# One hybrid layer: attention with sink, recurrent state mixing, gated feed-forward

A Trainium2 kernel in raw Bass, and a series of changes to it. Each change is traced through the code, then its result is given.

The kernel runs block 0, which adds a 64-column sample part to its 512 tokens, and then three more blocks in `Fori(1, NB)`. Each block streams 120 weight units through the two `raw` buffers; the Scalar engine makes the rounded part `wh`, the Vector engine the remainder `wl`, and the Tensor engine forms three products per plane in PSUM. Between the projections and the output matmuls, `pair_steps` runs once for the sample part in block 0 and once for each 128-token pair, sharing attention and the state recurrence among the Vector, Scalar, Pool and Tensor engines. Each engine's steps raise its own step semaphore by one, and `pr.at` turns a step name into the cumulative count that a reader waits for. Constants and initial state arrive by six loads counted on `ld`, and `settled` is called between many waits and the instructions behind them.

## The inputs

The reference program's inputs, by name, type and shape:

~~~text
x_prompt: float32 [1, 2048, 1024]
x_sample: float32 [1, 32, 1024]
cache_attn_k: float32 [1, 1, 128, 2, 64]
cache_attn_v: float32 [1, 1, 128, 2, 64]
state_rwkv: float32 [1, 1, 8, 64, 64]
state_shift: float32 [1, 1, 1, 1792]
norm1_g: float32 [1, 1024]
w_in: float32 [1, 1024, 4608]
attn_sinks: float32 [1, 8]
mu_shift: float32 [1, 1792]
w0: float32 [1, 512]
w2: float32 [1, 64, 512]
a0: float32 [1, 512]
a2: float32 [1, 64, 512]
g2: float32 [1, 128, 512]
k_k: float32 [1, 512]
k_a: float32 [1, 512]
r_k: float32 [1, 8, 64]
lnx_g: float32 [1, 512]
lnx_b: float32 [1, 512]
w_branch: float32 [1, 2, 512, 1024]
w_out: float32 [1, 1024, 1024]
norm2_g: float32 [1, 1024]
w_ffn_gate: float32 [1, 1024, 2816]
w_ffn_up: float32 [1, 1024, 2816]
w_ffn_down: float32 [1, 2816, 1024]
final_norm_g: float32 [1024]
~~~

## The kernel

This version passes the check below. Parts that the changes do not touch are left out, as marked.

~~~python
from contextlib import ExitStack
import concourse.bass as bass
from concourse import mybir
F32 = mybir.dt.float32
F32R = mybir.dt.float32r
ALU = mybir.AluOpType
ACT = mybir.ActivationFunctionType
AX = mybir.AxisListType.X
D = 1024
CH = 64
NSAMP = 32
KD = D // 128
DFF = 2816
NFF = DFF // 128
GROUPS = (8, 8, 6)
NRW = 14
NPL = 6 + NRW
BT = 512
NB = 4
MT = BT + CH
NPAIR = BT // 128
NTOK = CH + NB * BT
U_GA = NPL
U_BR = U_GA + KD
U_WO = U_BR + 2 * KD
U_F = [U_WO + KD + sum(2 * g + KD for g in GROUPS[:i]) for i in range(len(GROUPS))]
NU = U_F[-1] + 2 * GROUPS[-1] + KD
WU = KD * 128
SCALE = 64 ** -0.5
EXPM05 = 0.6065306597126334
LN2 = 0.6931471805599453
RMS_EPS = 1e-6
GN_EPS = 64e-5
C_MU, C_W0, C_A0, C_KK, C_KA, C_RK, C_LG, C_LB = 0, 14, 18, 22, 26, 30, 34, 38
C_N1, C_N2, C_NF, C_SINK, NCOL = 42, 50, 58, 66, 70
M_ID, M_ONE, M_HEAD, M_MEAN, M_LM, M_YD, M_XD, NMAT = 0, 1, 2, 3, 4, 5, 6, 7
NEG = -1e30
def steps(engine, sample):
    chs = (0,) if sample else (0, 1)
    def each(*names):
        return [f"{n}{c}" for c in chs for n in names]
    def by(*names):
        return [f"{n}{c}" for n in names for c in chs]
# ... lines 44 to 58 left out
    if engine == "G":
        s = ["qb", "kvb", "xs1", "xs2", "xs3", "kk", "cm", "kkn", "kt3"]
        return s + each("yoE", "yoO", "pt1") + ["lg", "lb", "ob", "gate"]
    s = ["s0", "vt0", "kn", "z", "a", "g", "ptr0", "pv0"] + ([] if sample else ["s1", "vt1", "ptr1", "pv1"]) + ["bo"]
    s += by("lm") + each("xv", "tok") + by("s1_", "s2_", "s3_", "s4_") + each("s5_", "lv") + by("s6_", "s7_", "s8_")
    return s + each("q0", "o1", "sa", "ds", "o2") + ["mean", "var"]
class Pair:
    def __init__(self, g, tok):
        self.sample = g is None
        self.tok, self.chs = tok, (0,) if self.sample else (0, 1)
        self.w = CH * len(self.chs)
        self.n = len(self.chs)
        self.names = {e: steps(e, self.sample) for e in "VAGT"}
        if self.sample:
            self.base = dict.fromkeys("VAGT", 0)
        else:
            self.base = {e: g * len(steps(e, False)) + len(steps(e, True)) for e in "VAGT"}
    def at(self, engine, name):
        return self.base[engine] + (self.names[engine].index(name) + 1)
    def all(self, engine):
        return self.base[engine] + len(self.names[engine])
class Order:
    def __init__(self, pair, engine):
        self.names, self.n = pair.names[engine], 0
    def __call__(self, name):
        assert self.names[self.n] == name, (self.names[self.n], name)
        self.n += 1
    def end(self):
        assert self.n == len(self.names), self.names[self.n]
def hybrid_layer(nc, x, w, col, mats, loras, kv_cache, st_in, shift_in,
                 y, st_s, st_p, shift_s, shift_p, kv_s, kv_p):
    with ExitStack() as ctx:
        def sem(name):
            return ctx.enter_context(nc.semaphore(name))
        cursor = [17 * 1024]
        def place(name, shape, dt=F32, at=None):
            size = 4
            for n in shape[1:]:
                size *= n
            if at is None:
                at = cursor[0]
                cursor[0] += (size + 31) // 32 * 32
            return nc.alloc_sbuf_tensor_at(name, shape, dt, offset=at), at
        def new(name, shape, dt=F32):
            return place(name, shape, dt)[0]
        PLANE = 4 * MT
# ... lines 105 to 137 left out
        bkk = new("bkk", [128, 8, 3, CH])
        at_lm = cursor[0]
        lm = [new(f"lm{c}", [128, 2, 4, 128]) for c in range(2)]
        tk = [new(f"tk{c}", [128, 4, 2, CH]) for c in range(2)]
        at_end = cursor[0]
        sv = [new(f"sv{c}", [128, 4, 2, CH]) for c in range(2)]
        yd, yo, xd, pt, zl = ([new(f"{n}{c}", [128, 4, CH]) for c in range(2)] for n in ("yd", "yo", "xd", "pt", "zl"))
        xy, xy4 = ([new(f"{n}{c}", [128, 2, 4, CH]) for c in range(2)] for n in ("xy", "xyb"))
        at_a = [at_lm]
        def attn(name, shape):
            t, a = place(name, shape, F32, at_a[0])
            size = 4
            for n in shape[1:]:
                size *= n
            at_a[0] = a + size
            assert at_a[0] <= at_end
            return t
        qb = attn("qb", [128, 4, 128])
        kvb = attn("kvb", [128, 2, CH + 128])
        sm = attn("sm", [128, 4, 128])
        ptk = attn("ptk", [128, 4, 128])
        vtk = attn("vtk", [128, 128])
        mxs = attn("mxs", [128, 4, 4])
        at_d = [at_s]
        def dense(name, shape, dt=F32):
            t, a = place(name, shape, dt, at_d[0])
            size = 4
            for n in shape[1:]:
                size *= n
            at_d[0] = a + size
            return t
        ath, atl, rwh, rwl = (dense(n, [128, 4, MT], F32R) for n in ("ath", "atl", "rwh", "rwl"))
        fh, _ = place("fh", [128, KD, MT], F32R, at_s)
        fl, _ = place("fl", [128, KD, MT], F32R, at_s + KD * PLANE)
        xres = dense("xres", [128, KD, MT])
        sq = [dense(f"sq{i}", [128, MT]) for i in range(2)]
        acc, rs, e1, e2 = (dense(n, [128, MT]) for n in ("acc", "rs", "e1", "e2"))
        cursor[0] = max(cursor[0], at_d[0])
        assert cursor[0] <= nc.sbuf_usable_end, cursor[0]
        PS = ctx.enter_context(nc.psum_tensor("PS", [128, 8, 512], F32))
        shift_sv = sem("shift_sv")
        ini = sem("ini")
        xin_ld = sem("xin_ld")
        xres_ld = sem("xres_ld")
        w_ld = [sem(f"w_ld{i}") for i in range(2)]
        hi_done, lo_done = sem("hi_done"), sem("lo_done")
        mm_done = sem("mm_done")
        bank_free = sem("bank_free")
        ga_exp, ga_done = sem("ga_exp"), sem("ga_done")
        gb_exp = sem("gb_exp")
        v_own = sem("v_own")
        rw = {"V": sem("dve_steps"), "A": sem("act_steps"), "G": sem("pool_steps"), "T": sem("pe_steps")}
        b_hi, b_lo = sem("b_hi"), sem("b_lo")
        m_sum, m_hi, m_lo = sem("m_sum"), sem("m_hi"), sem("m_lo")
        n1_sq, n1_sum, n1_ms, n1_rs = sem("n1_sq"), sem("n1_sum"), sem("n1_ms"), sem("n1_rs")
        n1_t, n1_hi, n1_lo = sem("n1_t"), sem("n1_hi"), sem("n1_lo")
        n2_sq, n2_sum, n2_ms, n2_rs = sem("n2_sq"), sem("n2_sum"), sem("n2_ms"), sem("n2_rs")
        n2_t, n2_hi, n2_lo = sem("n2_t"), sem("n2_hi"), sem("n2_lo")
        y_done, y_st = sem("y_done"), sem("y_st")
        f_exp, f_own, f_hi, f_lo = sem("f_exp"), sem("f_own"), sem("f_hi"), sem("f_lo")
        saved, lead = sem("saved"), sem("lead")
        s_reset = sem("s_reset")
        s_shift, s_sstate, s_out = sem("s_shift"), sem("s_sstate"), sem("s_out")
        ld = sem("ld")
        passed = sem("passed")
        LDALL = 16 * 6
        block = ctx.enter_context(nc.Block())
        def half(b0):
            return (2, MT // 2) if b0 else (1, BT)
        def view(ap, b0):
            h, n = half(b0)
            return ap.rearrange("p (h n) -> p h n", h=h)
        def psv(bank, b0):
            h, n = half(b0)
            return PS[:, bank:bank + h, 0:n]
        def T_(b0):
            return MT if b0 else BT
        def cv(c, n, width):
            return cst[:, c:c + n].unsqueeze(2).to_broadcast([128, n, width])
        def mrep(m, n, p0=0, p1=128, c0=0, c1=128):
            return mat[p0:p1, m, c0:c1].unsqueeze(1).to_broadcast([p1 - p0, n, c1 - c0])
        def mmd(u):
            return u + 3
        def free(u):
            return u + 3
        def summed(m, j):
            return m * (KD + 1) + (j + 2)
        def settled(eng):
            eng.sem_inc(passed, 1)
        def blocks(eng, body):
            body(eng, 0, True)
            with eng.Fori(1, NB) as b:
                body(eng, b, False)
        def ring(b, off, i=0):
            return b * NU + i * 2 + off
        def landed(b, off, i=0):
            return (b * (NU // 2) + i + (off // 2 + 1)) * 16
        @block.sync
        def _(sp):
            sp.dma_start(xin[:], x[:, :, 0:MT]).then_inc(xin_ld, 16)
            sp.dma_start(cst[:], col).then_inc(ld, 16)
            sp.dma_start(mat[:], mats).then_inc(ld, 16)
            sp.dma_start(lora[:], loras).then_inc(ld, 16)
            sp.dma_start(kvp[:, :, 0:CH], kv_cache[:, :, CH:2 * CH]).then_inc(ld, 16)
            sp.dma_start(st[:], st_in).then_inc(ld, 16)
            sp.dma_start(rws[:], shift_in).then_inc(ld, 16)
            sp.dma_start(kv_s[:, :, 0:128 - NSAMP], kv_cache[:, :, NSAMP:128]).then_inc(s_out, 16)
            def load_units(b, off, n):
                with sp.Fori(0, n // 2) as i:
                    for p in range(2):
                        sp.wait_ge(lo_done, ring(b, off + p - 1, i))
                        settled(sp)
                        sp.dma_start(raw[p][:], w[i * 2 + (off + p)]).then_inc(w_ld[p], 16)
            def body(sp, b, b0):
                if b0:
                    for p in range(2):
                        sp.dma_start(raw[p][:], w[p]).then_inc(w_ld[p], 16)
                    load_units(b, 2, NPL)
                    sp.wait_ge(bank_free, free(NPL - 1))
                    sp.wait_ge(shift_sv, 2)
                    sp.dma_start(shift_s, rws[:]).then_inc(s_shift, 16)
                    sp.dma_start(kv_s[:, :, 128 - NSAMP:128], kvp[:, :, CH:CH + NSAMP]).then_inc(s_out, 16)
                    sp.wait_ge(rw["V"], Pair(None, 0).at("V", "st20"))
                    sp.dma_start(st_s, st[:]).then_inc(s_sstate, 16)
                    load_units(b, NPL + 2, U_BR - NPL)
                else:
                    load_units(b, 0, U_BR + 2)
                sp.wait_ge(b_lo, b * 8 + 8)
                settled(sp)
                T = T_(b0)
                src = x[:, :, 0:MT] if b0 else x[:, :, bass.ds(b * BT + CH, BT)]
                sp.dma_start(xres[:, :, 0:T], src).then_inc(xres_ld, 16)
                load_units(b, U_BR + 2, U_F[0] - U_BR)
                sp.wait_ge(m_lo, b * KD + (KD + 1))
                settled(sp)
                sp.dma_start(xin[:, :, 0:BT], x[:, :, bass.ds(b * BT + MT, BT)]).then_inc(xin_ld, 16)
                load_units(b, U_F[0] + 2, NU - U_F[0] - 2)
            blocks(sp, body)
            sp.wait_ge(lo_done, NB * NU - 1)
            sp.dma_start(raw[0][:], w[0]).then_inc(w_ld[0], 16)
            sp.wait_ge(rw["V"], Pair(NB * NPAIR - 1, 0).all("V"))
            sp.dma_start(st_p, st[:]).then_inc(s_out, 16)
            sp.wait_ge(saved, 2 * NB)
            sp.dma_start(shift_p, rws[:]).then_inc(s_out, 16)
            sp.dma_start(kv_p, kvs[:]).then_inc(s_out, 16)
            sp.wait_ge(s_out, 16 * 5)
            sp.wait_ge(s_shift, 16)
            sp.wait_ge(s_sstate, 16)
            sp.wait_ge(y_st, 16 * KD * NB)
        def half_rows(par):
            return slice(64 * par, 64 * par + 64)
        @block.tensor
        def _(pe):
            def unit(b, b0, off, i, mh_, ml_, bank, back, planes=range(KD), k0=0, planes_lo=None, wait_k=None):
                u, p = ring(b, off, i), off % 2
                pe.wait_ge(hi_done, u + 1)
                pe.wait_ge(lo_done, u + 1)
                pe.wait_ge(bank_free, u + (3 - back))
                h, n = half(b0)
                for k in planes:
                    if wait_k:
                        pe.wait_ge(*wait_k(k))
                    cols = slice(128 * k, 128 * k + 128)
                    for a, (wt, mv) in enumerate(((wh[p], mh_), (wh[p], ml_), (wl[p], mh_))):
                        for f in range(h):
                            mm = pe.matmul(PS[:, bank + f, 0:n], wt[:, cols], mv[:, k - k0, f * n:f * n + n],
                                           start=(k == k0 and a == 0), stop=(k == planes[-1] and a == 2))
                return mm
            def norm_sum(b0, s, bank):
                h, n = half(b0)
                for f in range(h):
                    mm = pe.matmul(PS[:, bank + f, 0:n], mat[:, M_ONE], s[:, f * n:f * n + n], start=True, stop=True)
                return mm
            def pair_steps(b, b0, pr, i):
                step = Order(pr, "T")
                V, A, G = rw["V"], rw["A"], rw["G"]
                done = rw["T"]
                W, n = pr.w, pr.n
                def flat(t):
                    return t[:].rearrange("p a w -> p (a w)")[:, 0:4 * W]
                xsf = xs[:].rearrange("p a w -> p (a w)")
                def xsl(plane, a=0, z=None):
                    return xsf[:, plane * W + a:plane * W + (W if z is None else z)]
                def filler(f):
                    unit(b, b0, U_GA + f, i, hh, hl, 0, 1).then_inc(mm_done, 1)
                def scores(c):
                    if c == 0:
                        pe.wait_ge(G, pr.at("G", "kvb"))
                        pe.wait_ge(bank_free, b * NU + free(NPL - 1))
                        if not pr.sample:
                            pe.wait_ge(V, pr.base["V"])
                            pe.wait_ge(A, pr.base["A"])
                    else:
                        pe.wait_ge(A, pr.at("A", "ptr0"))
                    settled(pe)
                    for j in range(4):
                        for kv in range(2):
                            r = half_rows(kv)
                            mm = pe.matmul(PS[r, 2, 128 * j:128 * j + 128], qb[r, j, CH * c:CH * c + CH],
                                           kvb[r, 0, CH * c:CH * c + 128], start=True, stop=True)
                    step(f"s{c}")
                    mm.then_inc(done, 1)
                    if c:
# ... lines 341 to 385 left out
                for c in pr.chs:
                    pe.wait_ge(G, pr.at("G", "kt3"))
                    pe.wait_ge(V, pr.at("V", "bv"))
                    if c == 1:
# ... lines 390 to 399 left out
                def tiles(bank, col, lhs, rhs, turn=False):
                    for j in range(4):
                        for par in range(2):
                            src = half_rows(1 - par if turn else par)
                            mm = pe.matmul(PS[half_rows(par), bank, col + CH * j:col + CH * j + CH],
                                           lhs(src, j, par), rhs(src, j, par), start=True, stop=True)
                    return mm
                def of(t):
                    return lambda r, j, par: t[r, j, :]
                def part(t, k):
                    return lambda r, j, par: t[r, k, j, :]
# ... lines 411 to 527 left out
            def body(pe, b, b0):
                with pe.Fori(0, NPL // 2) as i:
                    for p in range(2):
                        wk = (lambda k: (n1_lo, b * KD + (k + 1))) if p == 0 else None
                        unit(b, b0, p, i, hh, hl, 2 * p, 2, wait_k=wk).then_inc(mm_done, 1)
                if b0:
                    pair_steps(b, b0, Pair(None, 0), None)
                with pe.Fori(0, NPAIR) as i:
                    pair_steps(b, b0, Pair(b * NPAIR + i, i * 128 + (CH if b0 else 0)), i)
                for e in "AV":
                    pe.wait_ge(rw[e], Pair(b * NPAIR + (NPAIR - 1), 0).all(e))
                settled(pe)
                with pe.Fori(0, KD) as d:
                    unit(b, b0, U_BR, d, hh, hl, 2, 2).then_inc(mm_done, 1)
                    unit(b, b0, U_BR + 1, d, ath, atl, 4, 2, range(4),
                         wait_k=lambda k: (b_lo, b * 8 + (k + 1)))
                    unit(b, b0, U_BR + 1, d, rwh, rwl, 6, 2, range(4, 8), 4,
                         wait_k=lambda k: (b_lo, b * 8 + (k + 1))).then_inc(mm_done, 1)
                with pe.Fori(0, KD // 2) as i:
                    for p in range(2):
                        unit(b, b0, U_WO + p, i, mh, ml, 2 * p, 2,
                             wait_k=lambda k: (m_lo, b * KD + (k + 2))).then_inc(mm_done, 1)
                pe.wait_ge(n2_sum, summed(b * 2, KD))
                settled(pe)
                norm_sum(b0, acc, 4).then_inc(n2_ms, 1)
                for s, g in enumerate(GROUPS):
                    with pe.Fori(0, g) as i:
                        for p in range(2):
                            wk = (lambda k: (n2_lo, b * KD + (k + 1))) if p == 0 and s == 0 else None
                            unit(b, b0, U_F[s] + p, i, hh, hl, 2 * p, 2, wait_k=wk).then_inc(mm_done, 1)
                    pe.wait_ge(f_lo, b * NFF + (sum(GROUPS[:s + 1]) + 1))
                    settled(pe)
                    with pe.Fori(0, KD // 2) as i:
                        for p in range(2):
                            unit(b, b0, U_F[s] + 2 * g + p, i, fh, fl, 2 * p, 2, range(g)).then_inc(mm_done, 1)
                    if s == 1:
                        pe.wait_ge(n1_sum, b * (KD + 1) + 2 * (KD + 1))
                        settled(pe)
                        norm_sum(False, nsum, 4).then_inc(n1_ms, 1)
                pe.wait_ge(n2_sum, summed(b * 2 + 1, KD))
                settled(pe)
                norm_sum(b0, acc, 6).then_inc(n2_ms, 1)
            pe.wait_ge(ld, LDALL)
            pe.wait_ge(n1_sum, KD + 1)
            norm_sum(True, nsum, 4).then_inc(n1_ms, 1)
            pe.matmul(PS[:, 6, 0:2], mat[:, M_ONE], mat[:, M_ONE, 0:2], start=True, stop=True).then_inc(mm_done, 2)
            blocks(pe, body)
        @block.scalar
        def _(act):
            def split(b, off, i, first=False):
                u, p = ring(b, off, i), off % 2
                act.wait_ge(w_ld[p], landed(b, off, i))
                if not isinstance(u, int) or u >= 2:
                    act.wait_ge(mm_done, mmd(u - 2) if isinstance(u, int) else u + 1)
                act.activation(wh[p][:], raw[p][:], ACT.Copy).then_inc(hi_done, 1)
            def squares(T, src, out, sem_sq, sem_sum, count):
                if not isinstance(count, int) or count > 0:
                    act.wait_ge(sem_sum, count)
                settled(act)
                act.activation(out[:, 0:T], src, ACT.Square).then_inc(sem_sq, 1)
            def rstd(T, b0, bank, out, sem_ms, ms, sem_rs, rsn):
                act.wait_ge(sem_ms, ms)
                act.activation(view(out[:, 0:T], b0), psv(bank, b0), ACT.Ln, bias=bias[:, 0:1],
                               scale=1.0 / D).then_inc(sem_rs, 1)
                act.wait_ge(sem_rs, rsn + 1)
                act.activation(out[:, 0:T], out[:, 0:T], ACT.Exp, scale=-0.5).then_inc(sem_rs, 1)
            def pair_steps(b, b0, pr, i):
                step = Order(pr, "A")
                V, A, G, Tn = rw["V"], rw["A"], rw["G"], rw["T"]
                W, n = pr.w, pr.n
                def v4(t):
                    return t[:].rearrange("p a w -> p (a w)")[:, 0:4 * W]
                xsf = xs[:].rearrange("p a w -> p (a w)")
                def go(name, out, in_, func, **kw):
                    step(name)
                    act.activation(out, in_, func, **kw).then_inc(A, 1)
                def gates_exp(f):
                    act.wait_ge(mm_done, mmd(ring(b, U_GA + f, i)))
                    settled(act)
                    act.activation(view(ga[:, i * 2 + f, 0:T_(b0)], b0), psv(0, b0), ACT.Exp,
                                   scale=-1.0).then_inc(ga_exp, 1)
                def soft(c):
                    act.wait_ge(Tn, pr.at("T", f"vt{c}"))
                    go(f"vt{c}", vtk[:], PS[:, 3, 0:128], ACT.Copy)
                    act.wait_ge(V, pr.at("V", f"sub{c}"))
                    go(f"ex{c}", sm[:], sm[:], ACT.Exp)
                    act.wait_ge(V, pr.at("V", f"sk{c}"))
                    go(f"es{c}", mxs[:, 1, :], mxs[:, 1, :], ACT.Exp)
                def weigh(c):
                    act.wait_ge(Tn, pr.at("T", f"ptr{c}"))
                    go(f"ptr{c}", ptk[:].rearrange("p a w -> p (a w)"), PS[:, 2, :], ACT.Copy)
                    act.wait_ge(Tn, pr.at("T", f"pv{c}"))
                    settled(act)
                    go(f"at{c}", q[:, :, bass.ds(pr.tok + CH * c, CH)] if not pr.sample else q[:, :, 0:CH],
                       PS[:, 3, 0:256].rearrange("p (a w) -> p a w", a=4), ACT.Copy)
# ... lines 623 to 653 left out
                def flat2(t):
                    return t[:].rearrange("p k a w -> p (k a w)")
                def fl(t):
                    return t[:].rearrange("p a w -> p (a w)")
                def copies(name, st_, out, bank, width):
                    for c in pr.chs:
                        act.wait_ge(Tn, pr.at("T", f"{st_}{c}"))
                        go(f"{name}{c}", out(c), PS[:, bank + 2 * c, 0:width], ACT.Copy)
# ... lines 662 to 680 left out
            def body(act, b, b0):
                T = T_(b0)
# ... lines 683 to 730 left out
                        act.wait_ge(bank_free, free(ring(b, U_F[s] + 1, i)))
                        settled(act)
                        act.activation(fh[:, i, 0:T], acc[:, 0:T], ACT.Copy).then_inc(f_hi, 1)
                    with act.Fori(0, KD // 2) as i:
                        for p in range(2):
                            off = U_F[s] + 2 * g + p
                            split(b, off + 1, i)
                            if s == 1:
                                act.wait_ge(xin_ld, b * 16 + 32)
                                squares(BT, xin[:, i * 2 + p, 0:BT], nt[p], n1_sq, n1_sum,
                                        b * (KD + 1) + i * 2 + (p + KD + 1))
                            if s == 2:
                                act.wait_ge(n1_t, b * KD + i * 2 + (p + KD + 1))
                                settled(act)
                                act.activation(hh[:, i * 2 + p, 0:BT], nt[p][:, 0:BT], ACT.Copy).then_inc(n1_hi, 1)
                                act.wait_ge(bank_free, free(ring(b, off, i)))
                                squares(T, xres[:, i * 2 + p, 0:T], sq[p], n2_sq, n2_sum,
                                        summed(b * 2 + 1, i * 2 + (p - 1)))
                    if s == 1:
                        rstd(BT, False, 4, nrs, n1_ms, b + 2, n1_rs, b * 2 + 2)
                rstd(T, b0, 6, rs, n2_ms, b * 2 + 2, n2_rs, b * 4 + 2)
                for d in range(KD):
                    act.wait_ge(y_done, b * KD + (d + 1))
                    settled(act)
                    dst = y[:, d, 0:MT] if b0 else y[:, d, bass.ds(b * BT + CH, BT)]
                    act.dma_start(dst, xres[:, d, 0:T]).then_inc(y_st, 16)
            act.preload_act_table_set("natural_log_exp_and_others")
            act.wait_ge(ld, LDALL)
            act.wait_ge(ini, 3)
            for d in range(KD):
                act.wait_ge(xin_ld, 16)
                squares(MT, xin[:, d, :], nt[d % 2], n1_sq, n1_sum, d)
            rstd(MT, True, 4, nrs, n1_ms, 1, n1_rs, 0)
            split(0, 0, 0)
            for d in range(KD):
                act.wait_ge(n1_t, d + 1)
                act.activation(hh[:, d, :], nt[d % 2][:], ACT.Copy).then_inc(n1_hi, 1)
            blocks(act, body)
        @block.gpsimd
        def _(pool):
            def pair_steps(b, b0, pr, i):
                step = Order(pr, "G")
                V, A, G, Tn = rw["V"], rw["A"], rw["G"], rw["T"]
                W, n = pr.w, pr.n
                def own(name):
                    pool.wait_ge(G, pr.at("G", name))
                    settled(pool)
                def v4(t):
                    return t[:].rearrange("p a w -> p (a w)")[:, 0:4 * W].rearrange("p (a w) -> p a w", a=4)
                xsv = xs[:].rearrange("p a w -> p (a w)")[:, 0:NRW * W].rearrange("p (a w) -> p a w", a=NRW)
                def tt_(name, out, a, bb_, op):
                    step(name)
                    pool.tensor_tensor(out, a, bb_, op).then_inc(G, 1)
                def cols(t, off, width):
                    return t[:, :, off:off + width] if pr.sample else t[:, :, bass.ds(pr.tok + off, width)]
                if not pr.sample:
                    for e in "VAGT":
                        pool.wait_ge(rw[e], pr.base[e])
                settled(pool)
                step("qb")
                pool.tensor_copy(qb[:, :, 0:W], cols(q, 0, W)).then_inc(G, 1)
                step("kvb")
                pool.tensor_copy(kvb[:, :, 0:CH + W], cols(kvp, 0, CH + W)).then_inc(G, 1)
                tt_("xs1", xsv, cols(rwp, 0, W), cols(rwp, 1, W), ALU.subtract)
                own("xs1")
                tt_("xs2", xsv, xsv, cv(C_MU, NRW, W), ALU.mult)
                own("xs2")
                tt_("xs3", xsv, xsv, cols(rwp, 1, W), ALU.add)
                own("xs3")
                tt_("kk", v4(kk), xsv[:, 4:8], cv(C_KK, 4, W), ALU.mult)
                pool.wait_ge(V, pr.at("V", "scan"))
                settled(pool)
                tt_("cm", v4(zz), v4(cc), v4(zz), ALU.subtract)
                pool.wait_ge(A, pr.at("A", "n3"))
                settled(pool)
                tt_("kkn", v4(kk), v4(kk), v4(pp), ALU.mult)
                pool.wait_ge(V, pr.at("V", "ktl"))
                settled(pool)
                step("kt3")
                pool.tensor_copy(bkk[:, 0:4 * n, 2, :], bkk[:, 0:4 * n, 0, :]).then_inc(G, 1)
                for c in pr.chs:
                    for par, name in enumerate(("E", "O")):
                        r = half_rows(par)
                        own(("kt3" if c == 0 else "pt10") if par == 0 else f"yoE{c}")
                        pool.wait_ge(V, pr.at("V", f"lm{name}{c}"))
                        settled(pool)
                        tt_(f"yo{name}{c}", yo[c][r], lm[c][r, par, :, CH:128], mrep(M_YD, 4, 64 * par, 64 * par + 64, 64, 128),
                            ALU.mult)
                    pool.wait_ge(V, pr.at("V", f"ydO{c}"))
                    own(f"yoO{c}")
                    tt_(f"pt1{c}", pt[c][:], yd[c][:], mrep(M_XD, 4, c0=64, c1=128), ALU.add)
                pool.wait_ge(V, pr.at("V", "on"))
                settled(pool)
                tt_("lg", v4(ip), v4(ip), cv(C_LG, 4, W), ALU.mult)
                own("lg")
                tt_("lb", v4(ip), v4(ip), cv(C_LB, 4, W), ALU.add)
                own("lb")
                tt_("ob", v4(ip), v4(ip), v4(kt), ALU.add)
                own("ob")
                tt_("gate", cols(rwp[:, 0:4], 0, W), v4(ip), v4(gg), ALU.mult)
                step.end()
            def body(pool, b, b0):
                T = T_(b0)
                pool.wait_ge(bank_free, b * NU + free(NPL - 1))
                if b0:
                    pool.tensor_copy(rwp[:, :, 0:1], rws[:]).then_inc(shift_sv, 1)
                    pool.wait_ge(shift_sv, 1)
                    pool.tensor_copy(rws[:], rwp[:, :, NSAMP:NSAMP + 1]).then_inc(shift_sv, 1)
                    pair_steps(b, b0, Pair(None, 0), None)
                    pool.wait_ge(s_shift, 16)
                else:
                    pool.wait_ge(y_st, b * (16 * KD))
                    pool.wait_ge(saved, b * 2)
                    settled(pool)
                    pool.tensor_copy(kvp[:, :, 0:CH], kvs[:, :, CH:2 * CH]).then_inc(lead, 1)
                    pool.tensor_copy(rwp[:, :, 0:1], rws[:]).then_inc(lead, 1)
                    pool.wait_ge(lead, b * 2)
                    settled(pool)
                with pool.Fori(0, NPAIR) as i:
                    pair_steps(b, b0, Pair(b * NPAIR + i, i * 128 + (CH if b0 else 0)), i)
                pool.tensor_copy(kvs[:], kvp[:, :, CH + T - 128:CH + T]).then_inc(saved, 1)
                pool.tensor_copy(rws[:], rwp[:, :, T:T + 1]).then_inc(saved, 1)
                for j in range(8):
                    dst, hi, src = (atl, ath, q) if j < 4 else (rwl, rwh, rwp)
                    pool.wait_ge(b_hi, b * 8 + (j + 1))
                    settled(pool)
                    pool.tensor_tensor(dst[:, j % 4, 0:T], src[:, j % 4, 0:T], hi[:, j % 4, 0:T],
                                       ALU.subtract).then_inc(b_lo, 1)
                with pool.Fori(0, KD) as d:
                    pool.wait_ge(m_hi, b * KD + d + 1)
                    settled(pool)
                    pool.tensor_tensor(ml[:, d, 0:T], acc[:, 0:T], mh[:, d, 0:T], ALU.subtract).then_inc(m_lo, 1)
                for d in range(KD):
                    pool.wait_ge(n2_hi, b * KD + (d + 1))
                    settled(pool)
                    pool.tensor_tensor(hl[:, d, 0:T], sq[d % 2][:, 0:T], hh[:, d, 0:T],
                                       ALU.subtract).then_inc(n2_lo, 1)
                for s, g in enumerate(GROUPS):
                    with pool.Fori(0, g) as i:
                        pool.wait_ge(f_hi, b * NFF + i + (sum(GROUPS[:s]) + 1))
                        settled(pool)
                        pool.tensor_tensor(fl[:, i, 0:T], acc[:, 0:T], fh[:, i, 0:T], ALU.subtract).then_inc(f_lo, 1)
                with pool.Fori(0, KD // 2) as i:
                    for p in range(2):
                        pool.wait_ge(n1_hi, b * KD + i * 2 + (p + KD + 1))
                        settled(pool)
                        pool.tensor_tensor(hl[:, i * 2 + p, 0:BT], nt[p][:, 0:BT], hh[:, i * 2 + p, 0:BT],
                                           ALU.subtract).then_inc(n1_lo, 1)
            pool.wait_ge(ld, LDALL)
            pool.memset(scratch[:, 0:1], 0.0).then_inc(m_lo, 1)
            pool.memset(scratch[:, 1:2], 0.0).then_inc(f_lo, 1)
            for d in range(KD):
                pool.wait_ge(n1_hi, d + 1)
                pool.tensor_tensor(hl[:, d, :], nt[d % 2][:], hh[:, d, :], ALU.subtract).then_inc(n1_lo, 1)
            blocks(pool, body)
        @block.vector
        def _(dve):
            def split(b, off, i):
                u, p = ring(b, off, i), off % 2
                dve.wait_ge(hi_done, u + 1)
                dve.tensor_tensor(wl[p][:], raw[p][:], wh[p][:], ALU.subtract).then_inc(lo_done, 1)
            def clear(s, sem_sum, wait):
                dve.wait_ge(*wait)
                dve.memset(s[:], 0.0).then_inc(sem_sum, 1)
            def add_sq(T, s, src, sem_sq, nth, sem_sum, count):
                dve.wait_ge(sem_sq, nth)
                dve.wait_ge(sem_sum, count)
                dve.tensor_tensor(s[:, 0:T], s[:, 0:T], src[:, 0:T], ALU.add).then_inc(sem_sum, 1)
            def scaled(T, out, src, c, d, r):
                return dve.scalar_tensor_tensor(out=out, in0=src, scalar=cst[:, c + d:c + d + 1],
                                                in1=r[:, 0:T], op0=ALU.mult, op1=ALU.mult)
            def pair_steps(b, b0, pr, i):
                step = Order(pr, "V")
                V, A, G, Tn = rw["V"], rw["A"], rw["G"], rw["T"]
                W, n = pr.w, pr.n
                def own(name):
                    dve.wait_ge(V, pr.at("V", name))
                def v4(t):
                    return t[:].rearrange("p a w -> p (a w)")[:, 0:4 * W].rearrange("p (a w) -> p a w", a=4)
                def v8(t):
                    return t[:].rearrange("p a w -> p (a w)")[:, 0:4 * W].rearrange("p (a w) -> p a w", w=CH)
                def fl(t):
                    return t[:].rearrange("p a w -> p (a w)")[:, 0:4 * W]
                xsf = xs[:].rearrange("p a w -> p (a w)")
                def xp(plane):
                    return xsf[:, plane * W:(plane + 4) * W]
                def ps(bank):
                    return PS[:, bank, 0:4 * W]
                def tt_(name, out, a, bb_, op):
                    step(name)
                    dve.tensor_tensor(out, a, bb_, op).then_inc(V, 1)
                def ts_(name, out, a, s1, s2, op0, op1=None):
                    step(name)
                    (dve.tensor_scalar(out, a, s1, s2, op0, op1) if op1 else
                     dve.tensor_scalar(out, a, s1, None, op0)).then_inc(V, 1)
                def rc_(name, out, a):
                    step(name)
                    dve.reciprocal(out, a).then_inc(V, 1)
                def stt_(name, out, a, s, bb_, op0, op1):
                    step(name)
                    dve.scalar_tensor_tensor(out=out, in0=a, scalar=s, in1=bb_, op0=op0, op1=op1).then_inc(V, 1)
                def q4(bank, width):
                    return PS[:, bank, 0:4 * width].rearrange("p (a w) -> p a w", a=4)
                def gates_recip(f):
                    u = ring(b, U_GA + f, i)
                    g_ = ga[:, i * 2 + f, 0:T_(b0)]
                    dve.wait_ge(ga_exp, b * KD + i * 2 + (f + 1))
                    settled(dve)
                    dve.tensor_scalar(g_, g_, 1.0, None, ALU.add).then_inc(bank_free, 1)
                    dve.wait_ge(bank_free, free(u))
                    settled(dve)
                    dve.reciprocal(g_, g_).then_inc(ga_done, 1)
# ... lines 943 to 1036 left out
                def q8(bank, r=slice(0, 128), c0=0, width=CH):
                    return PS[r, bank, c0:c0 + 4 * width].rearrange("p (a w) -> p a w", a=4)
# ... lines 1039 to 1053 left out
                def grow(name, st_, bank, first=None):
                    for c in pr.chs:
                        dve.wait_ge(Tn, pr.at("T", f"{st_}{c}"))
                        tt_(f"{name}{c}", pt[c][:], pt[c][:], q8(bank + 2 * c), ALU.add)
# ... lines 1058 to 1088 left out
            def body(dve, b, b0):
                T = T_(b0)
# ... lines 1091 to 1127 left out
                def residual(off, i, p):
                    split(b, off + 1, i)
                    dve.wait_ge(mm_done, mmd(ring(b, off, i)))
                    dve.wait_ge(xres_ld, b * 16 + 16)
                    settled(dve)
                    xr = xres[:, i * 2 + p, 0:T]
                    dve.tensor_tensor(view(xr, b0), view(xr, b0), psv(2 * p, b0), ALU.add).then_inc(bank_free, 1)
# ... lines 1135 to 1211 left out
def kernel(**inputs):
# ... lines 1213 to 1217 left out
    def planes(m):
        return m.reshape(m.shape[0], -1, 128).transpose(2, 1, 0)
# ... lines 1220 to 1245 left out
    def cols(v):
        return v.reshape(-1, 128).T
# ... lines 1248 to 1263 left out
    def kv_in(m):
        return m.reshape(128, 128).T
# ... lines 1266 to 1275 left out
    args = [nc.dram_tensor(n, v.shape, F32, kind="ExternalInput").ap() for n, v in arrays.items()]
    args += [nc.dram_tensor(n, s_, F32, kind="ExternalOutput").ap() for n, s_ in outs.items()]
# ... lines 1278 to 1280 left out
    def kv_out(m, which):
        return m[:, which].T.reshape(1, 1, 128, 2, 64)
    def state_out(m):
        return m.reshape(2, 64, 4, 64).transpose(2, 0, 3, 1).reshape(1, 1, 8, 64, 64)
    def shift_out(m):
        return m[:, :, 0].T.reshape(1, 1, 1, NRW * 128)
# ... lines 1287 to 1290 left out
~~~

## The check

Each version is built for the chip and then run in the instruction-level simulator with its race detector on. The run must end, and the outputs must be finite and agree with the reference within bounds. A version can fail by a data race (a PSUM bank conflict among them), a semaphore race, a deadlock, NaN or inf, wrong values, a read of memory that it has not written, or a refusal by the build. The simulator fills memory that was never written with NaN and refuses most reads of bytes that still belong to an earlier tile.

## Change 1, to the kernel above

~~~diff
--- before.py
+++ after.py
@@ -199,7 +199,6 @@
         s_reset = sem("s_reset")
         s_shift, s_sstate, s_out = sem("s_shift"), sem("s_sstate"), sem("s_out")
         ld = sem("ld")
-        passed = sem("passed")
         LDALL = 16 * 6
         block = ctx.enter_context(nc.Block())
         def half(b0):
@@ -223,7 +222,7 @@
         def summed(m, j):
             return m * (KD + 1) + (j + 2)
         def settled(eng):
-            eng.sem_inc(passed, 1)
+            eng.wait_ge(ld, LDALL)
         def blocks(eng, body):
             body(eng, 0, True)
             with eng.Fori(1, NB) as b:
@@ -845,7 +844,6 @@
                     pool.tensor_copy(kvp[:, :, 0:CH], kvs[:, :, CH:2 * CH]).then_inc(lead, 1)
                     pool.tensor_copy(rwp[:, :, 0:1], rws[:]).then_inc(lead, 1)
                     pool.wait_ge(lead, b * 2)
-                    settled(pool)
                 with pool.Fori(0, NPAIR) as i:
                     pair_steps(b, b0, Pair(b * NPAIR + i, i * 128 + (CH if b0 else 0)), i)
                 pool.tensor_copy(kvs[:], kvp[:, :, CH + T - 128:CH + T]).then_inc(saved, 1)
~~~

The change removes `passed`, makes `settled` wait for `ld` to reach `LDALL`, and drops the `settled(pool)` call after the wait on `lead`. Two things are to be checked: whether `ld` reaches `LDALL` without depending on any engine stopped in `settled`, and whether the wait on `lead` still orders the copies into `kvp` and `rwp` before the reads in `pair_steps`.

Six loads raise `ld` by 16 each: `cst`, `mat`, `lora`, `kvp[:, :, 0:CH]`, `st` and `rws`, together 96, which is `LDALL`. The sync engine issues all six at the top of its stream, before `blocks(sp, body)`, and its first `settled(sp)` stands later, in `load_units`. No wait precedes the loads. The Trainium skill's "DMA: Bandwidth & Descriptors" states that DMA engines do not wait on semaphores, so 96 is reached whichever engine stands in `settled`. The wait asks for the whole sum, so no early part of one load can stand in for another.

In blocks 1 to 3 the Pool's two copies into `kvp` and `rwp` each raise `lead` by one on completion. The wait `b * 2` asks for 2, 4 and 6, every increment issued so far. It precedes `Fori(0, NPAIR)` in the Pool's stream, so `kvb`, which reads `kvp` columns 0 to 191 for the first pair, and `xs1`, which reads `rwp` from column 0, are issued only after both copies finished. The Tensor engine's `scores(0)` waits for `kvb` in turn.

Verdict: it passes the check.

Result: the version passed the check.

## Change 2, to the kernel above

~~~diff
--- before.py
+++ after.py
@@ -223,7 +223,7 @@
         def summed(m, j):
             return m * (KD + 1) + (j + 2)
         def settled(eng):
-            eng.sem_inc(passed, 1)
+            eng.wait_ge(ld, LDALL)
         def blocks(eng, body):
             body(eng, 0, True)
             with eng.Fori(1, NB) as b:
~~~

The change makes `settled` wait for `ld` to reach `LDALL` instead of incrementing `passed`, which stays allocated but unused. Two things are to be checked: whether the waits before each `settled` call still hold back the instruction that follows when another wait stands between them, and whether all six loads that raise `ld` are issued before any `settled` call on which they could depend.

In blocks 1 to 3 the Pool waits for `y_st` at `b * (16 * KD)`, then for `saved` at `b * 2`, then calls `settled(pool)`, then copies `kvs` into `kvp` and `rws` into `rwp`. With `b` = 1 the counts are 128 and 2. Its stream passes these waits one after another, and the copy comes behind all three. Once `saved` has shown 2, both saving copies of block 0 are finished, and they stay finished while the Pool stands at `ld`. A further condition can only delay the copy, never release it early.

Delay is harmless if `ld` always arrives. The loads of `cst`, `mat`, `lora`, `kvp`, `st` and `rws` add 16 each, 96 in all, equal to `LDALL`. The sync engine issues them before `blocks(sp, body)` with no wait in front; its first `settled(sp)` is inside `load_units`, called from `body`. Their completion needs no compute engine, so no circle can form. The Tensor, Scalar and Pool streams also wait for the same 96 before entering `blocks`, so their `settled` calls there pass at once. The unused `passed` is named by no wait in `settled`.

Verdict: it passes the check.

Result: the version passed the check.

## Change 3, on top of change 1

~~~diff
--- before.py
+++ after.py
@@ -175,6 +175,7 @@
         cursor[0] = max(cursor[0], at_d[0])
         assert cursor[0] <= nc.sbuf_usable_end, cursor[0]
         PS = ctx.enter_context(nc.psum_tensor("PS", [128, 8, 512], F32))
+        ld = sem("ld")
         shift_sv = sem("shift_sv")
         ini = sem("ini")
         xin_ld = sem("xin_ld")
@@ -198,7 +199,6 @@
         saved, lead = sem("saved"), sem("lead")
         s_reset = sem("s_reset")
         s_shift, s_sstate, s_out = sem("s_shift"), sem("s_sstate"), sem("s_out")
-        ld = sem("ld")
         LDALL = 16 * 6
         block = ctx.enter_context(nc.Block())
         def half(b0):
@@ -296,6 +296,7 @@
                 for k in planes:
                     if wait_k:
                         pe.wait_ge(*wait_k(k))
+                    settled(pe)
                     cols = slice(128 * k, 128 * k + 128)
                     for a, (wt, mv) in enumerate(((wh[p], mh_), (wh[p], ml_), (wl[p], mh_))):
                         for f in range(h):
@@ -810,13 +811,12 @@
                 for c in pr.chs:
                     for par, name in enumerate(("E", "O")):
                         r = half_rows(par)
-                        own(("kt3" if c == 0 else "pt10") if par == 0 else f"yoE{c}")
                         pool.wait_ge(V, pr.at("V", f"lm{name}{c}"))
                         settled(pool)
                         tt_(f"yo{name}{c}", yo[c][r], lm[c][r, par, :, CH:128], mrep(M_YD, 4, 64 * par, 64 * par + 64, 64, 128),
                             ALU.mult)
                     pool.wait_ge(V, pr.at("V", f"ydO{c}"))
-                    own(f"yoO{c}")
+                    settled(pool)
                     tt_(f"pt1{c}", pt[c][:], yd[c][:], mrep(M_XD, 4, c0=64, c1=128), ALU.add)
                 pool.wait_ge(V, pr.at("V", "on"))
                 settled(pool)
~~~

The change allocates `ld` first, calls `settled(pe)` for every plane in `unit`, and removes the Pool's own-step waits before `yoE`, `yoO` and `pt1`. Two things are to be checked: whether those Pool steps touch no bytes that a preceding unfinished Pool step writes or reads in conflict, and whether every wait on `pool_steps` still implies that the step it names has finished.

In the sample pair `yoE0`, `yoO0` and `pt10` write the lower half of `yo[0]`, its upper half, and `pt[0]`. They read `lm[0]`, `yd[0]` and `mat`, which none of the three writes, so no written byte conflicts. Their reads take different columns of `mat` but share partitions: `yoO0` takes `mat` on partitions 64 to 127 and `pt10` takes it on all 128. In the version it starts from, `settled(pool)` waits only for `ld` at 96, already met at the Pool's start, and `ydO0` counts `dve_steps`. The last Pool wait on `pool_steps` is `own("xs3")`, for 5; `yoO0` is step 11.

Q7 cores take rows from an instruction's first partition and are not held together between instructions. Core 0 reads 64–79 for `yoO0`; core 4, with no rows there, goes on to `pt10` and reads 64–79 too. Two cores can then read one slice at once.

Each step still raises `pool_steps` once, on completion, so the counts are not what breaks. A second fault, `yoO1` issued without a wait for `pt10`, needs chunk 1; the sample pair has only chunk 0 and runs first.

Verdict: it fails with a data race.

Result: the version failed with a data race.

~~~text
RaceCondition: Serialization hazard (Pool instruction with Q7 core 0 reading SBUF partitions 64-79 then Pool instruction with Q7 core 4 reading SBUF partitions 64-79): the earlier instruction is Pool instruction #28 and engine Pool is only synchronized with Pool instructions through #26 when the current instruction issues; two Q7 cores both reading, or both writing, the same 16 SBUF partitions at the same time can corrupt data and hang the Pool engine (seen on trn2 hardware). Make the Pool engine wait for the earlier instruction's completion before it issues the current one.
Earlier instruction:
[cut]
~~~

## Change 4, to the kernel above

~~~diff
--- before.py
+++ after.py
@@ -297,6 +297,7 @@
                 for k in planes:
                     if wait_k:
                         pe.wait_ge(*wait_k(k))
+                    settled(pe)
                     cols = slice(128 * k, 128 * k + 128)
                     for a, (wt, mv) in enumerate(((wh[p], mh_), (wh[p], ml_), (wl[p], mh_))):
                         for f in range(h):
@@ -811,7 +812,6 @@
                 for c in pr.chs:
                     for par, name in enumerate(("E", "O")):
                         r = half_rows(par)
-                        own(("kt3" if c == 0 else "pt10") if par == 0 else f"yoE{c}")
                         pool.wait_ge(V, pr.at("V", f"lm{name}{c}"))
                         settled(pool)
                         tt_(f"yo{name}{c}", yo[c][r], lm[c][r, par, :, CH:128], mrep(M_YD, 4, 64 * par, 64 * par + 64, 64, 128),
@@ -845,7 +845,6 @@
                     pool.tensor_copy(kvp[:, :, 0:CH], kvs[:, :, CH:2 * CH]).then_inc(lead, 1)
                     pool.tensor_copy(rwp[:, :, 0:1], rws[:]).then_inc(lead, 1)
                     pool.wait_ge(lead, b * 2)
-                    settled(pool)
                 with pool.Fori(0, NPAIR) as i:
                     pair_steps(b, b0, Pair(b * NPAIR + i, i * 128 + (CH if b0 else 0)), i)
                 pool.tensor_copy(kvs[:], kvp[:, :, CH + T - 128:CH + T]).then_inc(saved, 1)
~~~

The change adds `settled(pe)` for every plane in `unit`, removes the `own` wait before the `yoE` and `yoO` steps, and drops `settled(pool)` after the wait on `lead`. Two things are to be checked: whether the `yo` steps are independent of the Pool steps just before them, and whether `passed`, with the added increments over all blocks, stays within a semaphore's range.

In the first token pair of block 0, `chs` is (0, 1) and the base of `pool_steps` is 16, the sample pair's step count. `yoO0` is count 27, `pt10` 28, `yoE1` 29 and `yoO1` 30. `pt10` reads `yd[0]` and `mat` and writes `pt[0]`; `yoO1` reads `lm[1]` and `mat` and writes `yo[1]`, so they share no written byte.

The Pool's last wait on its own steps before `yoO1` is `own("yoO0")`, for 27. The waits for `lmE1` and `lmO1` count `dve_steps`, and `settled(pool)` only raises `passed`. Rows go to the Q7 cores from an instruction's first partition. In `pt10`, with 128 rows, core 4 reads partitions 64–79. In `yoO1`, whose rows start at 64, core 0 reads them. Core 0 can finish its shares of `pt10` and `yoE1` and enter `yoO1` while core 4 is still reading for `pt10`, since nothing holds the cores together between Pool instructions. Two cores can then read one 16-partition slice at once.

`settled(pe)` adds 944 to `passed` per block, but this pair comes in block 0, after 160 for the first 20 units.

Verdict: it fails with a data race.

Result: the version failed with a data race.

~~~text
RaceCondition: Serialization hazard (Pool instruction with Q7 core 4 reading SBUF partitions 64-79 then Pool instruction with Q7 core 0 reading SBUF partitions 64-79): the earlier instruction is Pool instruction #45 and engine Pool is only synchronized with Pool instructions through #44 when the current instruction issues; two Q7 cores both reading, or both writing, the same 16 SBUF partitions at the same time can corrupt data and hang the Pool engine (seen on trn2 hardware). Make the Pool engine wait for the earlier instruction's completion before it issues the current one.
Earlier instruction:
I-6257 :  PL TensorTensor out=[dt.float32@pt0_103_set:[[256, 128], [1, 256]]] in=[dt.float32@yd0_97_set:[[256, 128], [1, 256]], dt.float32@mat_69_set+832:[[896, 128], [0, 4], [1, 64]]] op=AluOpType.add  update:S[pool_steps]++1
Current instruction:
[cut]
~~~
